# A change to a kernel

A Trainium2 kernel in Tile. Each change is traced through the code before it is run; then its result is given, and at the end why.

## The inputs

From the reference program:

~~~python
D_MODEL = 1024
BATCH = 1
SEQ = 1024
DEPTH = 1
HEAD_DIM = 64
MIX_WIDTH = D_MODEL
A_HEADS = MIX_WIDTH // (2 * HEAD_DIM)
A_KV_HEADS = max(1, A_HEADS // 4)
B_HEADS = MIX_WIDTH // HEAD_DIM - A_HEADS
A_WIDTH = A_HEADS * HEAD_DIM
A_KV_WIDTH = A_KV_HEADS * HEAD_DIM
B_WIDTH = B_HEADS * HEAD_DIM
IN_WIDTH = A_WIDTH + 2 * A_KV_WIDTH + 3 * B_WIDTH
IN_SPLITS = (A_WIDTH, A_WIDTH + A_KV_WIDTH, A_WIDTH + 2 * A_KV_WIDTH,
             A_WIDTH + 2 * A_KV_WIDTH + B_WIDTH, A_WIDTH + 2 * A_KV_WIDTH + 2 * B_WIDTH)
ROPE_THETA = 10000.0
GRID_W = 64
Q_BLOCK = 128
DILATED_PATTERNS = ((128, 1), (512, 4), (2048, 16))
SUBSEQ_BLOCK = 64
N_GROUPS = 4
EXPERTS_PER_GROUP = 8
N_EXPERTS = N_GROUPS * EXPERTS_PER_GROUP
TOP_K = 2
D_EXPERT = D_MODEL // 2
MOE_BLOCK = 512
EPS = 1e-6
NEG_INF = -1e30
kernel_name = "hymba_axial_gqa_longnet_hmoe_encoder"
_drawn_inputs = setup_inputs
def setup_inputs(seed: int = 0) -> dict:
    key = jax.random.key(seed)
    ks = jax.random.split(key, 20)
    f32 = jnp.float32
    def nrm(k, shape, scale):
        return jax.random.normal(k, shape, f32) * scale
    def gain(k, shape):
        return 1.0 + 0.02 * jax.random.normal(k, shape, f32)
    return {
        "x": jax.random.normal(ks[0], (BATCH, SEQ, D_MODEL), f32),
        "norm1_g": gain(ks[1], (DEPTH, D_MODEL)),
        "w_in": nrm(ks[2], (DEPTH, D_MODEL, IN_WIDTH), D_MODEL ** -0.5),
        "q_norm_g": gain(ks[3], (DEPTH, HEAD_DIM)),
        "k_norm_g": gain(ks[4], (DEPTH, HEAD_DIM)),
        "out_norm_a_g": gain(ks[5], (DEPTH, A_WIDTH)),
        "out_norm_b_g": gain(ks[6], (DEPTH, B_WIDTH)),
        "w_out": nrm(ks[7], (DEPTH, MIX_WIDTH, D_MODEL), MIX_WIDTH ** -0.5),
        "norm2_g": gain(ks[8], (DEPTH, D_MODEL)),
        "router_group_w": nrm(ks[9], (DEPTH, D_MODEL, N_GROUPS), D_MODEL ** -0.5),
        "router_group_b": nrm(ks[10], (DEPTH, N_GROUPS), 0.01),
        "router_expert_w": nrm(ks[11], (DEPTH, D_MODEL, N_EXPERTS), D_MODEL ** -0.5),
        "router_expert_b": nrm(ks[12], (DEPTH, N_EXPERTS), 0.01),
        "w_gate": nrm(ks[13], (DEPTH, N_EXPERTS, D_MODEL, D_EXPERT), D_MODEL ** -0.5),
        "w_up": nrm(ks[14], (DEPTH, N_EXPERTS, D_MODEL, D_EXPERT), D_MODEL ** -0.5),
        "w_down": nrm(ks[15], (DEPTH, N_EXPERTS, D_EXPERT, D_MODEL), D_EXPERT ** -0.5),
        "final_norm_g": gain(ks[16], (D_MODEL,)),
    }
def setup_inputs(seed=0):
    import zlib
    import numpy as np
    out = dict(_drawn_inputs(seed))
    spreads = {}
    factors = {'q_norm_g': 2.941,
     'k_norm_g': 3.447,
     'out_norm_a_g': 3.767,
     'out_norm_b_g': 3.562,
     'norm2_g': 2.99,
     'router_group_b': 4.781,
     'router_expert_b': 5.988,
     'final_norm_g': 2.862}
    for name, (base, spread) in spreads.items():
        noise = np.random.default_rng([zlib.crc32(name.encode()), seed]).standard_normal(out[name].shape)
        drawn = base * np.exp(spread * noise) if base else spread * noise
        out[name] = __import__('jax').numpy.asarray(drawn.astype(out[name].dtype))
    for name, factor in factors.items():
        out[name] = (out[name] * factor).astype(out[name].dtype)
    return out
~~~

## The kernel

This version passes the check below. Parts that the changes do not touch are left out, as marked.

~~~python
import math
from contextlib import ExitStack
import numpy as np
import concourse.bass as bass
import concourse.tile as tile
from concourse import mybir
from concourse.bass import ds
from concourse._compat import with_exitstack
F32 = mybir.dt.float32
F32R = mybir.dt.float32r
BF = mybir.dt.bfloat16
I32 = mybir.dt.int32
U32 = mybir.dt.uint32
AF = mybir.ActivationFunctionType
OP = mybir.AluOpType
AX = mybir.AxisListType
P = 128
S = 1024
D = 1024
NT = S // P
HD = 64
NE = 32
FE = 512
EPS = 1e-6
NEG = -1e30
FAR = 1 << 20
RATE = 2.4
RATE_O = 1.5
RA = 3
RC = 17
KR = 5
PAT = (1, 0, 1, 1, 1, 1, 1, 0)
RB = 6
MAXC = 1024
def _window(j):
    return min(max(128 * j - 64, 0), S - 256)
def _tables():
    p = np.arange(P)
    tok = 128 * np.arange(NT)[None, :] + p[:, None]
    def inv_freq(dim):
        e = np.arange(0, dim, 2, dtype=np.float32) / np.float32(dim)
        return np.float32(1.0) / np.power(10000.0, e.astype(np.float64)).astype(np.float32)
    def rot(ang):
        c, s = np.cos(ang.astype(np.float64)), np.sin(ang.astype(np.float64))
        return np.concatenate([c, c, -s, s], -1).astype(np.float32)
    fa, fb = inv_freq(32), inv_freq(64)
    row, col = (tok // 64).astype(np.float32), (tok % 64).astype(np.float32)
    tab_a = rot(np.concatenate([row[..., None] * fa, col[..., None] * fa], -1))
    tab_b = rot(tok.astype(np.float32)[..., None] * fb)
    def add(mult):
        return np.where(mult == 2, 8 * math.log(2.0), np.where(mult == 1, 0.0, NEG)).astype(np.float32)
    q = np.arange(256)
    cls = []
    for t in range(2):
        k = 128 * t + p
        near = np.abs(k[:, None] - q[None, :]) <= 64
        same = (k[:, None] - q[None, :]) % 4 == 0
        cls.append(add(near.astype(int) + same))
    band = []
    for j in (0, 1, 1, 7):
        near = np.abs((128 * j + p)[:, None] - (_window(j) + q)[None, :]) <= 64
        band.append(add(near.astype(int)))
    masks = np.stack(cls + band, 1)
    eye = np.eye(P, dtype=np.float32)
    tri = (p[:, None] < p[None, :]).astype(np.float32)
    small = np.zeros((P, 64), np.float32)
    small[:, 0:32] = np.arange(32)
    small[:, 32] = 128.0 * (1 + p // 32)
    small[:, 33] = 128.0 * (5 + p // 32)
    small[:, 34] = p % 32
    small[:, 35] = p
    small[:, 36:60] = -0.5
    small[:, 60:64] = p[:, None] // 32 == np.arange(4)
    slots = np.broadcast_to(np.arange(P, dtype=np.float32), (P, P))
    mats = np.concatenate([eye, tri, small, slots], 1)
    back = (p[None, None, :] == 4 * (p % 32)[:, None, None] + np.arange(4)[None, :, None]).astype(np.float32)
    return {"tab_a": tab_a, "tab_b": tab_b, "masks": masks.astype(np.float32), "mats": mats, "back": back}
def _dram(t, offset, ap):
    return bass.AP(tensor=t.tensor, offset=t.offset + offset, ap=ap)
def _all(t, n, offset=0):
    return _dram(t, offset, [[0, P], [1, n]])
def _tokens(t, j):
    return t[0, P * j:P * j + P]
@with_exitstack
def tile_encoder(ctx, tc, I, out, dbg=None):
    nc = tc.nc
    V, A, G, T = nc.vector, nc.scalar, nc.gpsimd, nc.tensor
    def act(o, i, f=AF.Copy, **kw):
        A.activation(o, i, f, **kw)
    def rstd(o, ss, n):
        G.tensor_scalar(o, ss, 1.0 / n, EPS, op0=OP.mult, op1=OP.add)
        return G.tensor_tensor(o, o, small[:, 36:36 + o.shape[1]], op=OP.pow).ins
    def split(hi, lo, src, eng=None):
        act(hi, src)
        (eng or V).tensor_tensor(lo, src, hi, op=OP.subtract)
    def dump(name, ap, b=None):
        if dbg is not None and name in dbg:
            d = dbg[name]
            nc.sync.dma_start(d if b is None else d[:, 512 * b:512 * b + 512], ap)
    const = ctx.enter_context(tc.tile_pool(name="const", bufs=1))
    dram = ctx.enter_context(tc.tile_pool(name="dram", bufs=1, space=bass.MemoryType.DRAM))
    psum = {}
    def banks_for(stack, **bufs):
        psum.clear()
        pool = stack.enter_context(tc.tile_pool(name="psum", bufs=1, space=bass.MemoryType.PSUM))
        for tag, n in bufs.items():
            psum[tag] = (pool, n)
    def bank(tag, shape, dt=F32, name=None):
        pool, n = psum[tag]
        return pool.tile(shape, dt, tag=tag, name=name or f"ps_{tag}", bufs=n)
    mats = const.tile([P, 448], F32, name="mats")
    A.dma_start(mats, I["mats"])
    eye, tri, small, slots = mats[:, 0:128], mats[:, 128:256], mats[:, 256:320], mats[:, 320:448]
    eyer = const.tile([P, P], F32R, name="eyer")
    V.tensor_copy(eyer, eye)
    trib = const.tile([P, P], BF, name="trib")
    V.tensor_copy(trib, tri)
    oneb = const.tile([P, P], BF, name="oneb")
    V.memset(oneb, 1.0)
    bq_d = dram.tile([8, P, NT, 3 * HD], F32, name="bq_d")
    bk_d = dram.tile([8, P, NT, 2 * HD], F32, name="bk_d")
    bv_d = dram.tile([S, 512], F32, name="bv_d")
    xn_d = dram.tile([S, D], F32, name="xn_d")
    y_d = dram.tile([S, D], F32, name="y_d")
    slot_d = [dram.tile([MAXC * NE, 2], I32, name=f"slot_d{i}") for i in range(4)]
    more_d = dram.tile([256, 4], I32, name="more_d")
    count = const.tile([1, 1], I32, name="count")
    proj = ctx.enter_context(tc.tile_pool(name="proj", bufs=1))
    q_a = proj.tile([P, NT, 512], F32, name="q_a")
# ... lines 130 to 133 left out
    inp = inx.enter_context(tc.tile_pool(name="inp", bufs=1, side="right"))
    inp2 = inx.enter_context(tc.tile_pool(name="inp2", bufs=3, side="right"))
    u_hi = [inp.tile([P, 8, P], F32R, name=f"uh{j}") for j in range(NT)]
    u_lo = [inp.tile([P, 8, P], F32R, name=f"ul{j}") for j in range(NT)]
    tab_b = inp.tile([P, NT, 128], F32, name="tab_b")
    tab_q = inp.tile([P, NT, 128], F32, name="tab_q")
    kst = att.enter_context(tc.tile_pool(name="kst", bufs=2))
# ... lines 141 to 144 left out
    def load_chunk(n):
        w_raw[n] = []
        for kk in range(4):
            raw = inp2.tile([P, 2, 256], F32, name="raw", bufs=5)
            nc.sync.dma_start(raw, _dram(I["w_in"], kk * 256 * 2304 + chunks[n][2],
                                         [[2304, P], [P * 2304, 2], [1, 256]]))
            w_raw[n].append(raw)
    def split_chunk(n):
        w_in[n] = []
        for kk in range(4):
            wh = inp2.tile([P, 2, 256], F32R, name="wih", bufs=6)
            wl = inp2.tile([P, 2, 256], F32R, name="wil", bufs=6)
            split(wh, wl, w_raw[n][kk])
            w_in[n].append((wh, wl))
    def rotary(q, tab, tmp):
        heads = q.shape[2]
        t = tmp.rearrange("p (j h a d) -> p j h a d", j=2, a=2, d=32)[:, :, :heads]
        for j in range(2):
            qv = q[:, j].rearrange("p h (a d) -> p h a d", a=2)
            for a in range(2):
                s = tab[:, j, None, 64 + 32 * a:96 + 32 * a].to_broadcast([P, heads, 32])
                V.tensor_tensor(t[:, j, :, a], qv[:, :, 1 - a], s, op=OP.mult)
        for j in range(2):
            c = tab[:, j, None, 0:64].to_broadcast([P, heads, HD])
            V.tensor_tensor(q[:, j], q[:, j], c, op=OP.mult)
            V.tensor_tensor(q[:, j], q[:, j], t[:, j].rearrange("p h a d -> p h (a d)"), op=OP.add)
    def norm_rotary(q, tab):
        heads = q.shape[2]
        tmp = inp2.tile([P, 512], F32, name="rot", bufs=1)
        t = tmp.rearrange("p (j h d) -> p j h d", j=2, d=HD)[:, :, :heads]
        r = inp2.tile([P, 2, 8], F32, name="rq")
        rv = r.rearrange("p n (j h) -> p n j h", j=2)[:, :, :, :heads]
        for j in range(2):
            G.tensor_tensor(t[:, j], q[:, j], q[:, j], op=OP.mult)
            V.tensor_reduce(rv[:, 0, j], t[:, j], axis=AX.X, op=OP.add)
            rstd(rv[:, 1, j], rv[:, 0, j], HD)
        rotary(q, tab, tmp)
        for j in range(2):
            V.tensor_tensor(q[:, j], q[:, j], rv[:, 1, j, :, None].to_broadcast([P, heads, HD]), op=OP.mult)
    def job(n, jp):
        ps = bank("ip", [P, 2, 256])
        for k in range(8):
# ... lines 187 to 192 left out
            yield
        what, c0, _ = chunks[n]
        js = slice(2 * jp, 2 * jp + 2)
        if what == "kv":
            act(kv_a[:, js], ps)
            norm_rotary(kv_a[:, js, 0:128].rearrange("p j (h d) -> p j h d", d=HD), tab_k[:, js])
        elif what == "qa":
            act(q_a[:, js, c0:c0 + 256], ps)
            norm_rotary(q_a[:, js, c0:c0 + 256].rearrange("p j (h d) -> p j h d", d=HD), tab_q[:, js])
        else:
            t = inp2.tile([P, 2, 256], F32, name="stage", bufs=2)
            act(t, ps)
            if what < 2:
                tmp = inp2.tile([P, 512], F32, name="rot", bufs=1)
                rotary(t.rearrange("p j (h d) -> p j h d", d=HD), tab_b[:, js], tmp)
            if what == 2:
                nc.sync.dma_start(bv_d[256 * jp:256 * jp + 256, c0:c0 + 256].rearrange("(j p) c -> p j c", p=P), t)
            else:
                th = inp2.tile([P, 2, 256], F32R, name="sth", bufs=1)
                tl = t.bitcast(F32R)
                split(th, tl, t)
                for part, src in enumerate((th, th, tl) if what == 0 else (tl, th)):
                    to = (bq_d, bk_d)[what][c0 // 64:c0 // 64 + 4, :, js, HD * part:HD * part + HD]
                    for jj in range(2):
                        nc.sync.dma_start(to[:, :, jj].rearrange("h p d -> p h d"),
                                          src[:, jj].bitcast(F32).rearrange("p (h d) -> p h d", d=HD))
        yield
    def run(g):
        for _ in g:
            pass
    def flipped(dst, src, rows):
        for b in range(2):
            ps = bank("x", [P, 4, P], F32R)
            for i in range(4):
                T.transpose(ps[:rows, i], src[:, 4 * b + i], eyer)
            act(dst[:rows, 512 * b:512 * b + 512].rearrange("p (j i) -> p j i", j=4), ps[:rows])
            yield
    def keys(src, kst, tmp):
        st = tmp.tile([P, NT, 2, HD], F32R, name="k_st", bufs=1)
        split(st[:, :, 0], st[:, :, 1], src)
        k2 = kst.tile([P, S], F32R, name="k2")
        k1 = kst.tile([66, S], F32R, name="k1")
        with tc.issue_after(rows_x[NT - 1][2]):
            G.memset(k1[64:66].bitcast(F32), 1.0)
        yield from flipped(k2, st.rearrange("p j a d -> p j (a d)"), P)
        act(k1[0:64], k2[0:64])
        yield
        return k2, k1
    def queries(src, qst):
        qh = qst.tile([P, NT, 2, HD], F32R, name="q_st", bufs=1)
        ql = qst.tile([P, NT, 66], F32R, name="ql_st")
        act(qh, src[:, :, None, :].to_broadcast([P, NT, 2, HD]))
        V.tensor_tensor(ql[:, :, 0:64], src, qh[:, :, 0], op=OP.subtract)
        q2 = qst.tile([P, S], F32R, name="q2")
        yield from flipped(q2, qh.rearrange("p j a d -> p j (a d)"), P)
        return q2, ql
    def shifts(ql, m, qst):
        t = qst.tile([P, NT], F32, name="negm")
        V.tensor_scalar(t, m, -1.0, None, op0=OP.mult)
        V.tensor_copy(ql[:, :, 64], t)
        V.tensor_tensor(ql[:, :, 65], t, ql[:, :, 64], op=OP.subtract)
        q1 = qst.tile([66, S], F32R, name="q1")
        yield from flipped(q1, ql, 66)
        return q1
    first = ExitStack()
    f1 = first.enter_context(tc.tile_pool(name="f1", bufs=1))
    f2 = first.enter_context(tc.tile_pool(name="f2", bufs=2))
    tab_k = f1.tile([P, NT, 128], F32, name="tab_k")
    kv_a = f1.tile([P, NT, 256], F32, name="kv_a")
    g1 = f1.tile([P, D], F32, name="g1")
    rows_x = {}
    def first_sums(j):
        x = f2.tile([P, D], F32, name="x", bufs=3)
        nc.sync.dma_start(x, _tokens(I["x"], j))
        ss = f2.tile([P, 2], F32, name="ss", bufs=3)
        junk = f2.tile([P, D], BF, name="junk", bufs=1)
        act(junk, x, AF.Square, accum_out=ss[:, 0:1])
        rows_x[j] = x, ss, rstd(ss[:, 1:2], ss[:, 0:1], D)
# ... lines 271 to 275 left out
    gq = f1.tile([P, 4, HD], F32, name="gq")
# ... lines 277 to 279 left out
    for j in range(NT):
# ... lines 281 to 285 left out
        u = f2.tile([P, D], F32, name="u")
# ... lines 287 to 292 left out
        if j == 1:
            split_chunk(0)
            with tc.issue_after(rows_x[2][2]):
                for n in range(2):
                    for a in range(2):
                        G.tensor_copy(gq[:, 2 * n + 1, 32 * a:32 * a + 32], gq[:, 2 * n, 32 - 32 * a:64 - 32 * a])
                G.tensor_tensor(tab_k, tab_q, gb[:, 1][:, None, :].to_broadcast([P, NT, 128]), op=OP.mult)
                G.tensor_tensor(tab_q, tab_q, gb[:, 0][:, None, :].to_broadcast([P, NT, 128]), op=OP.mult)
        if j % 2:
            run(job(0, j // 2))
    load_chunk(1)
    split_chunk(1)
    init = f1.tile([P, NE * MAXC // P, 2], I32, name="init")
    with tc.issue_after(rows_x[NT - 1][2]):
        G.memset(init, 0)
        G.iota(init[:, :, 0], pattern=[[1, NE * MAXC // P]], base=FAR, channel_multiplier=NE * MAXC // P)
        for t in slot_d:
            G.dma_start(t.rearrange("(p i) f -> p i f", p=P), init)
    kv = {}
    def prepare_keys():
        for g in range(2):
            k2, k1 = yield from keys(kv_a[:, :, 64 * g:64 * g + 64], kst, f1)
            v = kst.tile([P, NT, P], F32R, name="v_st")
            split(v[:, :, 0:64], v[:, :, 64:128], kv_a[:, :, 128 + 64 * g:192 + 64 * g])
            kv[g] = k2, k1, v
            yield
# ... lines 319 to 324 left out
    dump("kv_a", kv_a)
    first.close()
    def rest_of_projection():
        for n in range(2, 9):
            if n not in w_raw:
                load_chunk(n)
            split_chunk(n)
            if n + 1 < 9:
                load_chunk(n + 1)
            for jp in range(4):
                yield from job(n, jp)
    turn = [0]
    def weights(p, s, pp, share):
        ph = pp.tile([P, 512], F32R, name="ph", bufs=3)
        pl = pp.tile([P, 512], F32R, name="pl", bufs=3)
        act(p, s, AF.Exp, scale=0.125)
        act(ph, p)
        turn[0] += share
        e = V
        if turn[0] >= 1:
            e, turn[0] = G, turn[0] - 1
        e.tensor_tensor(pl, p, ph, op=OP.subtract)
        return ph, pl
    def attend(n, stages, steps, ahead, pace):
        state, at = {}, {}
        def stage(k, h):
            state[h] = yield from stages[k](h, state.get(h))
        def advance(g, times):
            for _ in range(times):
                if next(g, g) is g:
                    return False
            return True
# ... lines 357 to 378 left out
    qst = att.enter_context(tc.tile_pool(name="qst", bufs=2))
    pp = att.enter_context(tc.tile_pool(name="pp", bufs=2))
    onef = const.tile([P, 2], F32, name="onef")
    V.memset(onef, 1.0)
    eye2 = const.tile([P, HD], F32, name="eye2")
    V.tensor_tensor(eye2, eye[:, 0:64], eye[:, 64:128], op=OP.add)
    def prepare_a(h, _):
        k2, k1, v = kv[h // 4]
        q2, ql = yield from queries(q_a[:, :, 64 * h:64 * h + 64], qst)
        m2 = qst.tile([P, NT, 2], F32, name="m2")
# ... lines 389 to 394 left out
        m = qst.tile([P, NT], F32, name="m")
# ... lines 396 to 398 left out
    def steps_a(h, state):
# ... lines 400 to 402 left out
        for b in range(2):
            qs = slice(512 * b, 512 * b + 512)
            st = {}
            def front(kt, qs=qs, st=st):
# ... lines 407 to 410 left out
                p = pp.tile([P, 512], F32, name="p", bufs=3)
# ... lines 412 to 414 left out
                elif kt == 1:
                    st["s"] = pp.tile([P, 512], F32, name="psum")
                    G.tensor_tensor(st["s"], st["p"], p, op=OP.add)
                else:
                    G.tensor_tensor(st["s"], st["s"], p, op=OP.add)
            def back(kt, b=b, st=st):
                if kt == 0:
# ... lines 422 to 426 left out
                if kt == NT - 1:
                    o = pp.tile([P, 512], F32, name="o")
# ... lines 429 to 433 left out
                    r = pp.tile([P, 4], F32, name="rden")
                    V.reciprocal(r, ps[:, :, 64])
                    V.tensor_tensor(q_a[:, 4 * b:4 * b + 4, 64 * h:64 * h + 64], ps[:, :, 0:64],
                                    r[:, :, None].to_broadcast([P, 4, HD]), op=OP.mult)
            todo += [(lambda kt=kt, f=front: f(kt), lambda kt=kt, f=back: f(kt)) for kt in range(NT)]
        return todo
# ... lines 440 to 442 left out
    while side is not None:
        next(turns, None)
        due += RATE
        while due >= 1:
            due -= 1
            if next(side, side) is side:
                side = None
                break
    inx.close()
    obp = ctx.enter_context(tc.tile_pool(name="obp", bufs=1, side="right"))
    o_b = [obp.tile([P, 2, 512], F32, name=f"o_b{i}") for i in range(4)]
    attb = ExitStack()
    kst2 = attb.enter_context(tc.tile_pool(name="kst2", bufs=3, side="right"))
    qst2 = attb.enter_context(tc.tile_pool(name="qst2", bufs=2, side="right"))
    pp2 = attb.enter_context(tc.tile_pool(name="pp2", bufs=2, side="right"))
    mcon = attb.enter_context(tc.tile_pool(name="mcon", bufs=1, side="right"))
    masks = mcon.tile([P, 6, 256], F32, name="masks")
    A.dma_start(masks, I["masks"])
    mask_c, mask_w = masks[:, 0:2], masks[:, 2:6]
    back_m = mcon.tile([P, 4, P], F32, name="back")
    A.dma_start(back_m, I["back"])
    own = small[:, 60:64]
    groups = {0: (0, 0, 448), 1: (3, 320, 512), 2: (6, 704, 320)}
    k_st = [mcon.tile([P, NT, 2 * HD], F32R, name=f"k_st{i}") for i in range(2)]
    q_st = [mcon.tile([P, NT, 3 * HD + 2], F32R, name=f"q_st{i}") for i in range(2)]
    k1s = [mcon.tile([66, S], F32R, name=f"k1_{i}") for i in range(2)]
    v_ws = [mcon.tile([P, NT, 65], F32, name=f"v_w{i}") for i in range(2)]
    v_cs = [mcon.tile([P, 4, 2, 65], F32, name=f"v_c{i}") for i in range(2)]
# ... lines 471 to 476 left out
    def prepare_b(h, _):
# ... lines 478 to 482 left out
        k2 = kst2.tile([P, S], F32R, name="k2")
        yield from flipped(k2, k, P)
        q2 = qst2.tile([P, S], F32R, name="q2", bufs=3)
        yield from flipped(q2, q[:, :, 0:128], P)
        mc = qst2.tile([P, 4, 2], F32, name="mc", bufs=3)
        junk = qst2.tile([P, 256], F32, name="junk", bufs=1)
        for c in range(4):
# ... lines 490 to 492 left out
            for t in range(2):
                V.tensor_tensor_reduce(junk, ps[:, t], mask_c[:, t], 1.0, NEG, op0=OP.add, op1=OP.max,
                                       accum_out=mc[:, c, t:t + 1])
            yield
        return k2, q2, mc
    def finish_b(h, state):
# ... lines 499 to 503 left out
        mw = qst2.tile([P, NT], F32, name="mw")
        junk = qst2.tile([P, 256], F32, name="junk", bufs=1)
        mx = qst2.tile([P, 4, 4, 2], F32, name="mx")
        V.tensor_tensor(mx, mc[:, :, None, :].to_broadcast([P, 4, 4, 2]),
                        own[:, None, :, None].to_broadcast([P, 4, 4, 2]), op=OP.mult)
        pm = bank("x", [P, 4, 2])
        for c in range(4):
            T.matmul(pm, back_m[:, c], mx[:, c], start=(c == 0), stop=(c == 3))
        m = qst2.tile([P, NT], F32, name="m")
        V.tensor_copy(m.rearrange("p (t i) -> p t i", t=2), pm.rearrange("p i t -> p t i"))
        yield
        for j0 in range(0, NT, 2):
# ... lines 516 to 519 left out
            for t in range(2):
                w = 0 if j0 + t == 0 else 3 if j0 + t == NT - 1 else 1
                V.tensor_tensor_reduce(junk, ps[:, t], mask_w[:, w], 1.0, NEG, op0=OP.add, op1=OP.max,
                                       accum_out=mw[:, j0 + t:j0 + t + 1])
            yield
# ... lines 525 to 528 left out
        t = qst2.tile([P, NT], F32, name="negm")
        V.tensor_tensor(m, m, mw, op=OP.max)
        V.tensor_scalar(t, m, -1.0, None, op0=OP.mult)
        V.tensor_copy(q[:, :, 192], t)
        V.tensor_tensor(q[:, :, 193], t, q[:, :, 192], op=OP.subtract)
        q1 = qst2.tile([66, S], F32R, name="q1")
        yield from flipped(q1, q[:, :, 128:194], 66)
        return k2, k1, q2, q1, v_w, v_c
    def steps_b(h, state):
        k2, k1, q2, q1, v_w, v_c = state
        st = {}
        def masked(ps, mask):
            p = pp2.tile([P, 512], F32, name="p", bufs=3)
            V.tensor_tensor(p, ps.rearrange("p a b -> p (a b)"), mask.rearrange("p a b -> p (a b)"), op=OP.add)
            act(p, p, AF.Exp, scale=0.125)
            return p
        def front_c(c):
            ps = bank("b", [P, 2, 256])
            for t in range(2):
                ks = slice(512 * t + c, 512 * t + 512, 4)
                T.matmul(ps[:, t], k2[:, ks], q2[:, c::4], start=True, stop=False)
                T.matmul(ps[:, t], k1[:, ks], q1[:, c::4], start=False, stop=True)
            st["c", c] = masked(ps, mask_c)
        def back_c(c):
            if c == 0:
                st["o"] = pp2.tile([65, S], F32, name="ob", bufs=2)
            if c % 2 == 0:
                st["po"] = bank("ip", [P, 2, 256])
            po, cc = st["po"], c % 2
            p = st["c", c]
            for t in range(2):
                T.matmul(po[0:65, cc], v_c[:, c, t], p[:, 256 * t:256 * t + 256], start=(cc == 0 and t == 0),
                         stop=(t == 1), skip_group_check=True)
            if cc:
                act(st["o"].rearrange("p (i c) -> p c i", c=4)[:, c - 1:c + 1], po[0:65])
        def front_w(j0):
            ps = bank("b", [P, 2, 256])
            for t in range(2):
                j, w0 = j0 + t, _window(j0 + t)
                T.matmul(ps[:, t], k2[:, P * j:P * j + P], q2[:, w0:w0 + 256], start=True, stop=False)
                T.matmul(ps[:, t], k1[:, P * j:P * j + P], q1[:, w0:w0 + 256], start=False, stop=True)
            w = 0 if j0 == 0 else 2 if j0 == NT - 2 else 1
            st["w", j0] = masked(ps, mask_w[:, w:w + 2])
        def back_w(j0):
            p = st["w", j0]
            o = st["o"]
            for t in range(2):
# ... lines 576 to 583 left out
                if end:
                    V.tensor_tensor(o[:, b0:b0 + nb], o[:, b0:b0 + nb], po[0:65, 0:nb], op=OP.add)
            if j0 == NT - 2:
                for b in range(2):
# ... lines 588 to 590 left out
                    r = pp2.tile([P, 4], F32, name="rden")
                    V.reciprocal(r, ps[:, :, 64])
                    for i in range(2):
                        V.tensor_tensor(o_b[2 * b + i][:, :, 64 * h:64 * h + 64], ps[:, 2 * i:2 * i + 2, 0:64],
                                        r[:, 2 * i:2 * i + 2, None].to_broadcast([P, 2, HD]), op=OP.mult)
        return [(lambda c=c: front_c(c), lambda c=c: back_c(c)) for c in range(4)] + \
            [(lambda j=j: front_w(j), lambda j=j: back_w(j)) for j in range(0, NT, 2)]
# ... lines 598 to 600 left out
    dump("o_a", q_a)
    att.close()
    outb = ctx.enter_context(tc.tile_pool(name="outb", bufs=1))
    h_b = outb.tile([P, NT, 512], F32, name="h_b")
    raw_a = ctx.enter_context(tc.tile_pool(name="raw_a", bufs=RA))
    wo = ExitStack()
    wop = wo.enter_context(tc.tile_pool(name="wo", bufs=4))
    wk = wo.enter_context(tc.tile_pool(name="wk", bufs=2))
    w_out, raws = [], {}
    g_o = wk.tile([P, D], F32, name="g_o", bufs=1)
    def load_out(k):
        raws[k] = raw_a.tile([P, D], F32, name="raw")
        nc.sync.dma_start(raws[k], I["w_out"][0, P * k:P * k + P])
    def split_out(k):
        wh = wop.tile([P, D], F32R, name="woh")
        wl = wop.tile([P, D], F32R, name="wol")
        split(wh, wl, raws[k])
        w_out.append((wh, wl))
    def turned(o, i, tag):
        on = wk.tile([P, 512], F32, name="on")
        ss = wk.tile([P, 2], F32, name="ss2")
# ... lines 622 to 624 left out
        o_hi = wk.tile([P, 4, P], F32R, name="o_hi")
        o_lo = wk.tile([P, 4, P], F32R, name="o_lo")
# ... lines 627 to 631 left out
    def half_product(i, o, ps, b):
        for k in range(4):
            wh, wl = w_out[4 * i + k]
            for n, (lhs, rhs) in enumerate(((o[0], wh), (o[0], wl), (o[1], wh))):
                T.matmul(ps, lhs[:, k], rhs[:, 512 * b:512 * b + 512], start=(k == 0 and n == 0),
                         stop=(k == 3 and n == 2))
            yield
    def first_half():
# ... lines 640 to 649 left out
        for j in range(NT):
            x = [wk.tile([P, 512], F32, name="x2") for _ in range(2)]
# ... lines 652 to 657 left out
            for b, h in enumerate((q_a, h_b)):
                ps = bank("d", [P, 512])
                yield from half_product(0, now, ps, b)
                V.tensor_tensor(h[:, j], ps, x[b], op=OP.add)
        for k in range(4, 8):
            split_out(k)
# ... lines 664 to 670 left out
    run(more)
    attb.close()
    mixers.close()
    nraw = [-1]
    freed = []
    for i in range(4):
        freed += [t[:, 2 * i:2 * i + 2] for t in (q_a, h_b)] + ([o_b[i]] if i else [])
    NU = RA + RC + len(freed) + RB
    def raw_unit():
        nraw[0] += 1
        n = nraw[0] % NU
        if n < RC:
            return raw_c.tile([P, D], F32, name="rawc")
        if n < RC + RA:
            return raw_a.tile([P, D], F32, name="raw")
        if n < RC + RA + 11:
            return freed[n - RC - RA].rearrange("p a f -> p (a f)")
        return raw_b.tile([P, D], F32, name="rawb")
    def load_unit(e, i):
        raw = raw_unit()
        if i < 8:
            t, to = I[("w_gate", "w_up")[i % 2]][0], raw.rearrange("p (a f) -> p a f", a=2)
            rows = slice(P * (i // 2 * 2), P * (i // 2 * 2 + 2))
        else:
            t, to, rows = I["w_down"][0], raw, slice(P * (i - 8), P * (i - 7))
        if isinstance(e, int):
            t = t[e, rows]
        else:
            t = t[ds(e, 1), rows].rearrange("o r f -> (o r) f")
        nc.sync.dma_start(to, t.rearrange("(a p) f -> p a f", p=P) if i < 8 else t)
        return raw
    order = []
# ... lines 703 to 711 left out
    def load_until(n):
        for e, i in order[len(units):n]:
            units[e, i] = load_unit(e, i)
    lst = ctx.enter_context(tc.tile_pool(name="lst", bufs=1, side="right"))
    raw_c = ctx.enter_context(tc.tile_pool(name="raw_c", bufs=RC, side="right"))
    with tc.tile_pool(name="rt", bufs=1, side="right") as rt, \
            tc.tile_pool(name="wo2", bufs=2, side="right") as wo2, ExitStack() as st:
        banks_for(st, a=2, b=3, c=1, d=1, s=1)
        g2 = rt.tile([P, D], F32, name="g2")
        A.dma_start(g2, _all(I["norm2_g"], D))
        wr = rt.tile([P, 8, 36], F32, name="wr")
        A.dma_start(wr[:, :, 0:4], I["router_group_w"][0].rearrange("(k p) n -> p k n", p=P))
        A.dma_start(wr[:, :, 4:36], I["router_expert_w"][0].rearrange("(k p) n -> p k n", p=P))
        gk = rt.tile([P, 8], F32, name="gk")
        A.dma_start(gk, I["norm2_g"][0].rearrange("(k p) -> p k", p=P))
        G.tensor_tensor(wr, wr, gk[:, :, None].to_broadcast([P, 8, 36]), op=OP.mult)
        br = rt.tile([P, 36], F32, name="br")
        A.dma_start(br[:, 0:4], _all(I["router_group_b"], 4))
        A.dma_start(br[:, 4:36], _all(I["router_expert_b"], 32))
        cum = rt.tile([P, NE], BF, name="cum")
        V.memset(cum, 0.0)
        iota = small[:, 0:32]
        tiles = {}
        def mixed(j):
            tiles[j] = turned(o_b[j // 2][:, j % 2], 1, "a")
        def projected(j):
            o = tiles[j]
            ss = wo2.tile([P, 8], F32, name="ss3")
            h = (q_a[:, j], h_b[:, j])
            xn = wo2.tile([P, D], F32, name="xn")
            for b in range(2):
                bs = slice(512 * b, 512 * b + 512)
                ps = bank("b", [P, 512])
                run(half_product(1, o, ps, b))
                V.tensor_tensor(h[b], ps, h[b], op=OP.add)
                act(xn[:, bs], h[b], AF.Square, accum_out=ss[:, 4 + b:5 + b])
            V.tensor_tensor(ss[:, 6:7], ss[:, 4:5], ss[:, 5:6], op=OP.add)
            rstd(ss[:, 7:8], ss[:, 6:7], D)
            for b in range(2):
                bs = slice(512 * b, 512 * b + 512)
                V.scalar_tensor_tensor(xn[:, bs], h[b], ss[:, 7:8], g2[:, bs], op0=OP.mult, op1=OP.mult)
            nc.sync.dma_start(xn_d[P * j:P * j + P], xn)
            for b in range(2):
                nc.sync.dma_start(y_d[P * j:P * j + P, 512 * b:512 * b + 512], h[b])
            tiles[j] = h, ss
        def routed(j):
            h, ss = tiles[j]
            xt = wo2.tile([P, 8, P], F32, name="xt", bufs=1)
            for b in range(2):
                ps = bank("a", [P, 4, P])
                for k in range(4):
                    T.transpose(ps[:, k], h[b][:, k * P:k * P + P], eye)
                act(xt[:, 4 * b:4 * b + 4], ps)
            ps = bank("c", [P, 36])
            for k in range(8):
                T.matmul(ps, xt[:, k], wr[:, k], start=(k == 0), stop=(k == 7))
            lg = wo2.tile([P, 4 + 4 + 32], F32, name="lg")
            V.memset(lg[:, 4:8], NEG)
            for a, b in ((0, 4), (4, 36)):
                V.scalar_tensor_tensor(lg[:, 2 * a:b + a], ps[:, a:b], ss[:, 7:8], br[:, a:b], op0=OP.mult, op1=OP.add)
            top = wo2.tile([P, 8], F32, name="top")
            at = wo2.tile([P, 8], U32, name="at")
            V.max(top, lg[:, 0:8])
            V.max_index(at, top, lg[:, 0:8])
            r = wo2.tile([P, 16], F32, name="r")
            e4 = wo2.tile([P, 8], F32, name="e4")
            V.tensor_scalar(r[:, 0:1], top[:, 0:1], -1.0, None, op0=OP.mult)
            act(e4[:, 0:4], lg[:, 0:4], AF.Exp, bias=r[:, 0:1], accum_out=r[:, 1:2])
            V.tensor_copy(r[:, 3:4], at[:, 0:1])
            V.tensor_scalar(e4[:, 4:8], iota[:, 0:4], r[:, 3:4], 1.0, op0=OP.is_equal, op1=OP.subtract)
            V.tensor_scalar(e4[:, 4:8], e4[:, 4:8], -NEG, None, op0=OP.mult)
            le = wo2.tile([P, 4, 8], F32, name="le")
            V.tensor_tensor(le, lg[:, 8:40].rearrange("p (g e) -> p g e", g=4),
                            e4[:, 4:8, None].to_broadcast([P, 4, 8]), op=OP.add)
            le = le.rearrange("p g e -> p (g e)")
            top2 = wo2.tile([P, 8], F32, name="top2")
            at2 = wo2.tile([P, 8], U32, name="at2")
            V.max(top2, le)
            V.max_index(at2, top2, le)
            V.tensor_copy(r[:, 4:6], at2[:, 0:2])
            oh = wo2.tile([P, 2, NE], F32, name="oh")
            for k in range(2):
                V.tensor_scalar(oh[:, k], iota, r[:, 4 + k:5 + k], None, op0=OP.is_equal)
            ob = wo2.tile([P, NE], BF, name="ohb")
            V.tensor_tensor(ob, oh[:, 0], oh[:, 1], op=OP.add)
            pc = bank("d", [P, NE])
            T.matmul(pc, trib, ob, start=True, stop=False)
            T.matmul(pc, oneb, cum, start=False, stop=True)
            V.tensor_tensor(cum, cum, ob, op=OP.add)
            V.reciprocal(r[:, 2:3], r[:, 1:2])
            V.tensor_tensor(r[:, 7:8], top2[:, 1:2], top2[:, 0:1], op=OP.subtract)
            act(r[:, 6:7], r[:, 7:8], AF.Exp)
            V.tensor_scalar(r[:, 7:8], r[:, 6:7], 1.0, None, op0=OP.add)
            V.reciprocal(r[:, 7:8], r[:, 7:8])
            V.tensor_tensor(r[:, 8:9], r[:, 7:8], r[:, 2:3], op=OP.mult)
            V.tensor_tensor(r[:, 9:10], r[:, 8:9], r[:, 6:7], op=OP.mult)
            V.tensor_scalar(r[:, 10:11], small[:, 35:36], -1.0, float(S - P * j), op0=OP.mult, op1=OP.add)
            for k in range(2):
                tmp = wo2.tile([P, NE], F32, name="tmp")
                V.scalar_tensor_tensor(tmp, pc, 1.0, oh[:, k], op0=OP.mult, op1=OP.mult,
                                       accum_out=r[:, 12 + k:13 + k])
                put = wo2.tile([P, P], F32, name="put")
                V.tensor_scalar(put, slots, r[:, 12 + k:13 + k], None, op0=OP.is_equal)
                what = wo2.tile([P, 2, NE], F32, name="what")
                for n, col in enumerate((10, 8 + k)):
                    V.tensor_scalar(what[:, n], oh[:, k], r[:, col:col + 1], None, op0=OP.mult)
                T.matmul(first_at, put, what.rearrange("p a b -> p (a b)"), start=(j == 0 and k == 0),
                         stop=(j == NT - 1 and k == 1), skip_group_check=True)
            ent = lst.tile([P, 2, 2], I32, name="ent", bufs=NT)
            idx = lst.tile([P, 2], I32, name="idx", bufs=NT)
            V.tensor_scalar(ent[:, :, 0], small[:, 35:36].to_broadcast([P, 2]), float(P * j), None, op0=OP.add)
            V.tensor_copy(ent.bitcast(F32)[:, :, 1], r[:, 8:10])
            V.scalar_tensor_tensor(idx, r[:, 12:14], float(NE), r[:, 4:6], op0=OP.mult, op1=OP.add)
            tiles[j] = ent, idx
            dump(f"r{j}", r[:, 0:10])
            for b in range(2):
                dump(f"h{j}", h[b], b)
            dump(f"idx{j}", idx)
        def listed(j):
            ent, idx = tiles[j]
            for k in range(2):
                G.indirect_dma_start(out=slot_d[2 * (j % 2) + k][:, :],
                                     out_offset=bass.IndirectOffsetOnAxis(ap=idx[:, k:k + 1], axis=0),
                                     in_=ent[:, k], in_offset=None)
        load_until(RC)
        first_at = bank("s", [P, 2 * NE])
        mixed(0)
        for j in range(NT):
            if j + 1 < NT:
                mixed(j + 1)
            projected(j)
            if j + 1 == NT:
                wo.close()
                raw_b = ctx.enter_context(tc.tile_pool(name="raw_b", bufs=RB))
            if j:
                routed(j - 1)
                listed(j - 1)
            if j and j % 2 == 0:
                load_until(RC + RA + 3 * j // 2 - 1)
        x_g = o_b[0].rearrange("p a f -> p (a f)")
        G.memset(x_g, 0.0)
        routed(NT - 1)
        load_until(NU)
        rows = lst.tile([P, NE], I32, name="rows")
        gate = lst.tile([P, NE], F32, name="gate")
        V.tensor_scalar(rows, first_at[:, 0:NE], -1.0, float(S), op0=OP.mult, op1=OP.add)
        V.tensor_copy(gate, first_at[:, NE:2 * NE])
        cum4 = lst.tile([P, 4, NE], BF, name="cum4")
        V.tensor_copy(cum4, cum[:, None, :].to_broadcast([P, 4, NE]))
    moe = ExitStack()
    banks_for(moe, a=2, b=2, c=2, d=2)
    ex = moe.enter_context(tc.tile_pool(name="ex", bufs=2))
    wpart = moe.enter_context(tc.tile_pool(name="wpart", bufs=3))
    def list_blocks():
        pn = bank("a", [P, 8])
        T.matmul(pn[:, 0:1], cum4.rearrange("p a b -> p (a b)"), oneb[:, 0:1], start=True, stop=True)
        full = lst.tile([P, 2], F32, name="full")
        fullb = lst.tile([P, 2], BF, name="fullb")
        n1 = lst.tile([P, 1], F32, name="n1")
        V.tensor_copy(n1, pn[:, 0:1])
        V.tensor_tensor(full, n1.to_broadcast([P, 2]), small[:, 32:34], op=OP.is_gt)
        V.tensor_copy(fullb, full)
        pn = bank("a", [P, 8])
        T.matmul(pn[:, 0:2], trib, fullb, start=True, stop=False, skip_group_check=True)
        T.matmul(pn[:, 1:2], oneb, fullb[:, 0:1], start=False, stop=False, skip_group_check=True)
        T.matmul(pn[:, 2:3], oneb, fullb[:, 0:1], start=False, stop=False, skip_group_check=True)
        T.matmul(pn[:, 2:3], oneb, fullb[:, 1:2], start=False, stop=True, skip_group_check=True)
        V.tensor_copy(count, pn[0:1, 2:3])
        mrow = lst.tile([P, 2], F32, name="mrow")
        far = lst.tile([P, 1], F32, name="far")
        V.tensor_scalar(far, small[:, 35:36], float(FAR), None, op0=OP.add)
        V.scalar_tensor_tensor(mrow, full, 0.0, far.to_broadcast([P, 2]), op0=OP.is_equal, op1=OP.mult)
        mi = lst.tile([P, 2], I32, name="mi")
        V.tensor_tensor(mi, mrow, pn[:, 0:2], op=OP.add)
        ment = lst.tile([P, 2, 4], I32, name="ment")
        V.memset(ment, 0)
        for b in range(2):
            V.tensor_copy(ment[:, b, 0:1], small[:, 32 + b:33 + b])
            V.tensor_copy(ment[:, b, 1:2], small[:, 34:35])
            G.indirect_dma_start(out=more_d[:, :], out_offset=bass.IndirectOffsetOnAxis(ap=mi[:, b:b + 1], axis=0),
                                 in_=ment[:, b], in_offset=None, bounds_check=255, oob_is_err=False)
    def merged(t, n):
        rows = ex.tile([P, n], I32, name="rows", bufs=1)
        gate = ex.tile([P, n], F32, name="gate", bufs=1)
        V.tensor_reduce(rows, t.rearrange("p t n f -> p n f t")[:, :, 0], axis=AX.X, op=OP.min)
        V.tensor_reduce(gate, t.bitcast(F32).rearrange("p t n f -> p n f t")[:, :, 1], axis=AX.X, op=OP.max)
        return rows, gate
    def load_rows(rows):
        G.indirect_dma_start(out=x_g, out_offset=None, in_=xn_d[:, :],
                             in_offset=bass.IndirectOffsetOnAxis(ap=rows, axis=0),
                             bounds_check=S - 1, oob_is_err=False)
        return x_g
    def parts(raw):
        wh = wpart.tile([P, D], F32R, name="wh")
        wl = wpart.tile([P, D], F32R, name="wl")
        split(wh, wl, raw)
        return wh, wl
    def rows_in(xg):
        x_hi = ex.tile([P, 8, P], F32R, name="x_hi")
        x_lo = ex.tile([P, 8, P], F32R, name="x_lo")
        for b in range(2):
            ps = bank("a", [P, 4, P])
            for k in range(4):
                T.transpose(ps[:, k], xg[:, (4 * b + k) * P:(4 * b + k + 1) * P], eye)
            split(x_hi[:, 4 * b:4 * b + 4], x_lo[:, 4 * b:4 * b + 4], ps)
        return x_hi, x_lo, bank("b", [P, 512]), bank("c", [P, 512])
    def gate_up(st, u):
        x_hi, x_lo, pg, pu = st
        for n in range(8):
            wh, wl = parts(u[n])
            for i, (lhs, rhs) in enumerate(((x_hi, wh), (x_lo, wh), (x_hi, wl))):
                for a in range(2):
                    k = 2 * (n // 2) + a
                    T.matmul((pg, pu)[n % 2], lhs[:, k], rhs[:, 512 * a:512 * a + 512],
                             start=(k == 0 and i == 0), stop=(k == 7 and i == 2))
            yield
    def hidden(st):
        pg, pu = st[2:]
        sg = ex.tile([P, FE], F32, name="sg", bufs=1)
        act(sg, pg, AF.Silu)
        V.tensor_tensor(sg, sg, pu, op=OP.mult)
        return sg
    def down(sg, rows, gate, u):
        ps = bank("a", [P, 4, P])
        for k in range(4):
            T.transpose(ps[:, k], sg[:, P * k:P * k + P], eye)
        h_hi = ex.tile([P, 4, P], F32R, name="h_hi", bufs=1)
        h_lo = ex.tile([P, 4, P], F32R, name="h_lo", bufs=1)
        split(h_hi, h_lo, ps)
        yield
        py = [bank("d", [P, 512]) for _ in range(2)]
        for k in range(4):
            w = parts(u(k))
            for i, (lhs, n) in enumerate(((h_hi, 0), (h_lo, 0), (h_hi, 1))):
                for b in range(2):
                    T.matmul(py[b], lhs[:, k], w[n][:, 512 * b:512 * b + 512],
                             start=(k == 0 and i == 0), stop=(k == 3 and i == 2))
            yield
        y = ex.tile([P, D], F32, name="y", bufs=1)
        for b in range(2):
            act(y[:, 512 * b:512 * b + 512], py[b], scale=gate)
        G.indirect_dma_start(out=y_d[:, :], out_offset=bass.IndirectOffsetOnAxis(ap=rows, axis=0),
                             in_=y, in_offset=None, bounds_check=S - 1, oob_is_err=False, compute_op=OP.add)
        yield
    with tc.manual_schedule(engines={mybir.EngineType.PE}):
        before, st = iter(()), rows_in(load_rows(rows[:, 0:1]))
        listed(NT - 1)
        for e in range(NE):
            load_until(max(20 + 12 * e, NU))
            u = [units.get((e, i)) for i in range(8)]
            for n, _ in enumerate(gate_up(st, u)):
                for _ in range(PAT[n]):
                    next(before, None)
                if n == KR and e + 1 < NE:
                    coming = rows_in(load_rows(rows[:, e + 1:e + 2]))
            run(before)
            before = down(hidden(st), rows[:, e:e + 1], gate[:, e:e + 1], lambda k, e=e: units[e, 8 + k])
            st = coming
        load_until(len(order))
        run(before)
    list_blocks()
    gf = raw_c.tile([P, D], F32, name="rawc")
    nc.sync.dma_start(gf, _all(I["final_norm_g"], D))
    n = nc.values_load(count[0:1, 0:1], min_val=0, max_val=224, skip_runtime_bounds_check_because="counted")
    with tc.For_i(0, n, 1) as i:
        at = ex.tile([1, 4], I32, name="at")
        nc.sync.dma_start(at, more_d[ds(i, 1)])
        eng = (mybir.EngineType.SP, mybir.EngineType.Pool)
        first = nc.values_load(at[0:1, 0:1], engines=eng, min_val=0, max_val=MAXC - P,
                               skip_runtime_bounds_check_because="counted")
        e = nc.values_load(at[0:1, 1:2], engines=eng, min_val=0, max_val=NE - 1,
                           skip_runtime_bounds_check_because="counted")
        u = [load_unit(e, i) for i in range(12)]
        some = ex.tile([P, 4, 1, 2], I32, name="some", bufs=1)
        for i, t in enumerate(slot_d):
            G.dma_start(some[:, i], t.rearrange("(s e) f -> s e f", e=NE)[ds(first, P), ds(e, 1)])
        rows, gate = merged(some, 1)
        st = rows_in(load_rows(rows[:, 0:1]))
        run(gate_up(st, u))
        run(down(hidden(st), rows[:, 0:1], gate[:, 0:1], lambda k: u[8 + k]))
    moe.close()
    with tc.tile_pool(name="fin", bufs=4) as fin:
        for j in range(NT):
            ya = fin.tile([P, D], F32, name="ya")
            yb = fin.tile([P, D], BF, name="yb", bufs=1)
            nc.sync.dma_start(ya, y_d[P * j:P * j + P])
            ss = fin.tile([P, 2], F32, name="ss4")
            act(yb, ya, AF.Square, accum_out=ss[:, 0:1])
            rstd(ss[:, 1:2], ss[:, 0:1], D)
            V.scalar_tensor_tensor(ya, ya, ss[:, 1:2], gf, op0=OP.mult, op1=OP.mult)
            nc.sync.dma_start(_tokens(out, j), ya)
_INS = ["x", "norm1_g", "w_in", "q_norm_g", "k_norm_g", "out_norm_a_g", "out_norm_b_g", "w_out", "norm2_g",
        "router_group_w", "router_group_b", "router_expert_w", "router_expert_b", "w_gate", "w_up", "w_down",
        "final_norm_g"]
def kernel(**inputs):
    import concourse.bacc as bacc
    from concourse.bass_utils import run_bass_kernel_spmd
    nc = bacc.Bacc("TRN2", target_bir_lowering=False, num_devices=1)
    arrays = {n: np.ascontiguousarray(inputs[n]) for n in _INS}
    arrays.update(_tables())
    I = {}
    feed = {}
    for n, a in arrays.items():
        feed[f"in_{n}"] = a
        I[n] = nc.dram_tensor(f"in_{n}", a.shape, mybir.dt.from_np(a.dtype), kind="ExternalInput").ap()
    out = nc.dram_tensor("out", (1, S, D), F32, kind="ExternalOutput").ap()
    with tile.TileContext(nc, schedule_with_timeline_sim=True) as tc:
        tile_encoder(tc, I, out)
    r = run_bass_kernel_spmd(nc, [feed], core_ids=[0])
    return r.results[0]["out"]
~~~

## The check

Each version is built for the chip and then run in the instruction-level simulator with its race detector on. The run must end, and the outputs must be finite and agree with the reference within bounds. A version can fail by a data race, a semaphore race, a deadlock, NaN or inf, wrong values, a read of memory that it has not written, or a refusal by the build. The simulator fills memory that was never written with NaN and refuses most reads of bytes that still belong to an earlier tile. Tile gives a tile its slot at its first write; tiles of one tag take their slots in the order in which the code first writes them, while other ready work may be reordered; a deadlock over slots is found when the kernel is built. The race detector takes semaphore waits and drains, with what follows from them, as order. Queue order serves between TensorE's matmuls and transposes, except in the row-tile case below; on another engine it does not order a compute instruction's write after an earlier compute instruction's read, whatever the distance. It also counts as data races, when nothing orders them, two engines on one PSUM bank and 32-partition quadrant, reads included; two matmuls from different row tiles of one tiling mode into one bank and quadrant; and two Pool instructions in which different Q7 cores both read or both write the same 16 partitions, the cores being counted from each operand's start partition. A wait on an engine's compute instruction covers its earlier compute instructions. Most reads of SBUF or PSUM bytes last written under another tensor's name are refused, padding included.

## Change 1, to the kernel above

~~~diff
--- before.py
+++ after.py
@@ -25,12 +25,14 @@
 NEG = -1e30
 FAR = 1 << 20
 RATE = 2.4
+NX = 4
+JV = 6
 RATE_O = 1.5
 RA = 3
-RC = 17
+RC = 16
 KR = 5
 PAT = (1, 0, 1, 1, 1, 1, 1, 0)
-RB = 6
+RB = 7
 MAXC = 1024
 def _window(j):
     return min(max(128 * j - 64, 0), S - 256)
@@ -756,7 +758,7 @@
             tiles[j] = h, ss
         def routed(j):
             h, ss = tiles[j]
-            xt = wo2.tile([P, 8, P], F32, name="xt", bufs=1)
+            xt = wo2.tile([P, 8, P], F32, name="xt")
             for b in range(2):
                 ps = bank("a", [P, 4, P])
                 for k in range(4):
@@ -778,8 +780,7 @@
             V.tensor_scalar(r[:, 0:1], top[:, 0:1], -1.0, None, op0=OP.mult)
             act(e4[:, 0:4], lg[:, 0:4], AF.Exp, bias=r[:, 0:1], accum_out=r[:, 1:2])
             V.tensor_copy(r[:, 3:4], at[:, 0:1])
-            V.tensor_scalar(e4[:, 4:8], iota[:, 0:4], r[:, 3:4], 1.0, op0=OP.is_equal, op1=OP.subtract)
-            V.tensor_scalar(e4[:, 4:8], e4[:, 4:8], -NEG, None, op0=OP.mult)
+            V.tensor_scalar(e4[:, 4:8], iota[:, 0:4], r[:, 3:4], NEG, op0=OP.not_equal, op1=OP.mult)
             le = wo2.tile([P, 4, 8], F32, name="le")
             V.tensor_tensor(le, lg[:, 8:40].rearrange("p (g e) -> p g e", g=4),
                             e4[:, 4:8, None].to_broadcast([P, 4, 8]), op=OP.add)
@@ -811,16 +812,16 @@
                 V.scalar_tensor_tensor(tmp, pc, 1.0, oh[:, k], op0=OP.mult, op1=OP.mult,
                                        accum_out=r[:, 12 + k:13 + k])
                 put = wo2.tile([P, P], F32, name="put")
-                V.tensor_scalar(put, slots, r[:, 12 + k:13 + k], None, op0=OP.is_equal)
+                (V if j >= JV else G).tensor_scalar(put, slots, r[:, 12 + k:13 + k], None, op0=OP.is_equal)
                 what = wo2.tile([P, 2, NE], F32, name="what")
                 for n, col in enumerate((10, 8 + k)):
-                    V.tensor_scalar(what[:, n], oh[:, k], r[:, col:col + 1], None, op0=OP.mult)
+                    (V if j >= JV else G).tensor_scalar(what[:, n], oh[:, k], r[:, col:col + 1], None, op0=OP.mult)
                 T.matmul(first_at, put, what.rearrange("p a b -> p (a b)"), start=(j == 0 and k == 0),
                          stop=(j == NT - 1 and k == 1), skip_group_check=True)
             ent = lst.tile([P, 2, 2], I32, name="ent", bufs=NT)
             idx = lst.tile([P, 2], I32, name="idx", bufs=NT)
-            V.tensor_scalar(ent[:, :, 0], small[:, 35:36].to_broadcast([P, 2]), float(P * j), None, op0=OP.add)
-            V.tensor_copy(ent.bitcast(F32)[:, :, 1], r[:, 8:10])
+            G.tensor_scalar(ent[:, :, 0], small[:, 35:36].to_broadcast([P, 2]), float(P * j), None, op0=OP.add)
+            G.tensor_copy(ent.bitcast(F32)[:, :, 1], r[:, 8:10])
             V.scalar_tensor_tensor(idx, r[:, 12:14], float(NE), r[:, 4:6], op0=OP.mult, op1=OP.add)
             tiles[j] = ent, idx
             dump(f"r{j}", r[:, 0:10])
@@ -840,16 +841,14 @@
             if j + 1 < NT:
                 mixed(j + 1)
             projected(j)
-            if j + 1 == NT:
-                wo.close()
-                raw_b = ctx.enter_context(tc.tile_pool(name="raw_b", bufs=RB))
             if j:
                 routed(j - 1)
-                listed(j - 1)
             if j and j % 2 == 0:
                 load_until(RC + RA + 3 * j // 2 - 1)
         x_g = o_b[0].rearrange("p a f -> p (a f)")
         G.memset(x_g, 0.0)
+        wo.close()
+        raw_b = ctx.enter_context(tc.tile_pool(name="raw_b", bufs=RB))
         routed(NT - 1)
         load_until(NU)
         rows = lst.tile([P, NE], I32, name="rows")
@@ -955,7 +954,6 @@
         yield
     with tc.manual_schedule(engines={mybir.EngineType.PE}):
         before, st = iter(()), rows_in(load_rows(rows[:, 0:1]))
-        listed(NT - 1)
         for e in range(NE):
             load_until(max(20 + 12 * e, NU))
             u = [units.get((e, i)) for i in range(8)]
@@ -965,11 +963,14 @@
                 if n == KR and e + 1 < NE:
                     coming = rows_in(load_rows(rows[:, e + 1:e + 2]))
             run(before)
+            if e < NT:
+                listed(e)
+            if e == NT:
+                list_blocks()
             before = down(hidden(st), rows[:, e:e + 1], gate[:, e:e + 1], lambda k, e=e: units[e, 8 + k])
             st = coming
         load_until(len(order))
         run(before)
-    list_blocks()
     gf = raw_c.tile([P, D], F32, name="rawc")
     nc.sync.dma_start(gf, _all(I["final_norm_g"], D))
     n = nc.values_load(count[0:1, 0:1], min_val=0, max_val=224, skip_runtime_bounds_check_because="counted")
@@ -990,7 +991,7 @@
         run(gate_up(st, u))
         run(down(hidden(st), rows[:, 0:1], gate[:, 0:1], lambda k: u[8 + k]))
     moe.close()
-    with tc.tile_pool(name="fin", bufs=4) as fin:
+    with tc.tile_pool(name="fin", bufs=8) as fin:
         for j in range(NT):
             ya = fin.tile([P, D], F32, name="ya")
             yb = fin.tile([P, D], BF, name="yb", bufs=1)
~~~

### Trace

1. The hunks, in order.
- Constants: `NX` is added and used in no printed line; `JV = 6` picks an engine; `RC` 17 to 16, `RB` 6 to 7 (pools `raw_c`, `raw_b`).
- `xt` loses `bufs=1` and takes the two slots of `wo2`.
- Two VectorE instructions on `e4[:, 4:8]` become one, with `not_equal` and `mult`.
- `put` and `what` move to GpSimd for j < 6; both writes of `ent` move to GpSimd for every j.
- `listed(j - 1)` leaves the router loop; `wo.close()` and the opening of `raw_b` move after the loop.
- `listed(e)` for e = 0..7 and `list_blocks()` at e = 8 move into the expert loop (tags `ent`, `idx`, PSUM tag `a`, `slot_d`, `more_d`, `count`).
- `fin` goes from 4 to 8 slots.

2. The ring of weight units. `freed` holds 2 + 3 + 3 + 3 = 11 entries, matching `RC + RA + 11`. `NU` was 3 + 17 + 11 + 6 = 37 and is 3 + 16 + 11 + 7 = 37. Units 0..15 are `rawc`, 16..18 `raw`, 19..29 `freed`, 30..36 `rawb`. Is a freed tile overwritten too early?
- j = 2: `load_until(21)` reaches units 19 and 20, `q_a[:, 0:2]` and `h_b[:, 0:2]`; `routed(0)` and `routed(1)` precede it.
- j = 4: `load_until(24)` adds rows 2:4 and `o_b[1]`, after `routed(3)`.
- j = 6: `load_until(27)` adds rows 4:6 and `o_b[2]`, after `routed(5)`.

The bound moves with `RC`, so each overwrite follows its last reader. `raw_unit` first names `raw_b` at unit 30, in `load_until(NU)`, which is below the new opening line. The list `order` is built in lines left out.

3. Space. A unit is 1024 × 4 = 4096 bytes per partition. `raw_c` shrinks by 4096 and `xt` (8 × 128 × 4 = 4096) gains one slot, so the router phase is level. `raw_b` grows to 28672 bytes and opens after `wo.close()`, which releases `woh` and `wol` alone at 2 × 4 × 4096 = 32768 bytes. In the expert phase `raw_b` gains the 4096 that `raw_c` loses. `fin` grows by four `ya` slots, 16384 bytes, after `moe.close()`. That close releases `wpart` (2 × 3 × 4096 = 24576) and `x_hi`, `x_lo` (16384), plus `y`, `sg`, `h_hi`, `h_lo` (10240): 51200 bytes. The new `fin` needs 32768 + 2048 + 8 × 32 = 35072, which fits in the released bytes.

4. The later `wo.close()`. `routed(6)` and the memset of `x_g` now come before it. In SBUF, `routed` allocates from `wo2` and `lst` only, and `o_b[0]` is in `obp`. Nothing from `wop` or `wk` is used after the close, since `projected(7)` is the last reader of `w_out`.

5. The group mask. Before: `is_equal` minus 1 gives 0 or -1, times 1e30 gives 0 or -1e30. After: `not_equal` gives 0 for the chosen group and 1 elsewhere, times `NEG` gives -0.0 or -1e30. Adding -0.0 to a logit leaves it unchanged. The scalar `r[:, 3:4]` is written by the `tensor_copy` just above on VectorE, a read after write that Tile tracks. Whether the build takes `not_equal` on VectorE, the Trainium skill does not say.

6. The operands moved to GpSimd. The Trainium skill, page "PSUM — Partial Sum Buffer", states that GpSimd can neither read nor write PSUM. `put`, `slots`, `r`, `what`, `oh`, `small` and `ent` are all SBUF tiles; the reads of `pc` and `first_at` stay on VectorE. Every operand starts at partition 0 over 128 partitions, so in any two of these Pool instructions the same core serves the same 16 partitions and the detector's Pool rule is not met between them. `r[:, 12 + k]` comes from the VectorE `accum_out` above, and `r[:, 8:11]` from VectorE; these become cross-engine dependencies on a tile, for which Tile places semaphores.

7. Instruction forms on GpSimd. The new forms are `is_equal` and `mult` with a pointer scalar, and an fp32 `add` with an int32 output. `rstd` uses `G.tensor_scalar` with immediates only, which settles none of these. The Trainium skill does not say whether they are accepted, so this stays open as a build risk. The values are 128j + p, at most 1023, exact in fp32 and int32. The two writes to `ent` touch alternate words, columns 0 and 1.

8. Slots of `put` and `what`, two each. For j = 0, k = 0 and 1 fill both slots; j = 1, k = 0 takes slot 0 once the matmul into `first_at` has read it. At j = 6 the writer changes to VectorE and the release works alike. Each matmul depends only on its own `put` and `what`, so no cycle forms. The `start` flag and the bank of tag `s` are untouched.

9. Deferred `listed`. Does `tiles[e]` still hold the lists? `routed(j)` ends with `tiles[j] = ent, idx`, and no later call rewrites entry j. Both tags have `bufs=NT`, eight slots for eight tiles, in `lst`, which is entered on `ctx` and stays open. So `listed(0)` to `listed(7)` read live data. They scatter into `slot_d[2 * (j % 2) + k]`, filled earlier from `init`; j = 0, 2, 4, 6 share a tile and Tile orders those writes. The only reader is the `For_i` body, traced after the expert loop. The scatters removed from the router loop read only `ent` and `idx` and write `slot_d`, so no wait for the data of another buffer leaves with them.

10. `list_blocks()` at e = 8, inside the manual TensorE order. PSUM tag `a` has two slots. The order of allocation is: A1, A2 (`rows_in` for expert 9 at n = 5), with the `ps` of `down(7)` taken at n = 0; then `pn` first and second; then `ps` of `down(8)` at n = 0 of e = 9; then `rows_in` for expert 10.
- The first `pn` needs a slot freed by the `split` of an earlier bank, all traced before it.
- It is released by `V.tensor_copy(n1, pn[:, 0:1])`.
- The second is released by the copy into `count` and the add into `mi`. These need `full`, `far`, `mrow` and the four matmuls, none traced later.

No instruction depends on a later TensorE instruction, so the fixed order cannot block. `st` holds banks `b` and `c` only, and `hidden(st)` reads them after the inserted matmuls without sharing a bank. The inputs `cum4`, `trib`, `oneb` are written before the loop. `count` and `more_d` are read after it.

11. The final loop. Eight `ya` and eight `ss4` slots serve j = 0..7 with no reuse; `yb` keeps one slot. Each load of `y_d` follows the accumulating scatters traced earlier.

12. Weighing. No race, cycle, stale read or changed value follows from the printed lines. The riskiest new access is the second `pn` held in tag `a` amid the expert pipeline; `V.tensor_tensor(mi, mrow, pn[:, 0:2], op=OP.add)` releases it with only earlier inputs. Next is the late read of `ent` and `idx`, closed by `bufs=NT`. What stays open is a refusal of the GpSimd forms or of `not_equal` at build time, possible but supported by no line. The forecast is a pass.

Verdict before the run: it passes the check (chance of passing: 72 in 100).

### Result

The version passed the check.

## Why change 1 passed

A near version was refused by the build:

~~~text
ValueError: Not enough space for pool "wo2" with 19.4375 kb per partition, max_allocated=0 in MemoryType.SB. There was 18.125 kb per partition left
  Pool allocated at kernel.py:719
  line 1020, in kernel: tile_encoder(tc, I, out)
~~~

From that version to this one:

~~~diff
--- before.py
+++ after.py
@@ -26,11 +26,12 @@
 FAR = 1 << 20
 RATE = 2.4
+NX = 4
 JV = 6
 RATE_O = 1.5
 RA = 3
-RC = 17
+RC = 16
 KR = 5
 PAT = (1, 0, 1, 1, 1, 1, 1, 0)
-RB = 6
+RB = 7
 MAXC = 1024
 def _window(j):
@@ -841,7 +842,4 @@
                 mixed(j + 1)
             projected(j)
-            if j + 1 == NT:
-                wo.close()
-                raw_b = ctx.enter_context(tc.tile_pool(name="raw_b", bufs=RB))
             if j:
                 routed(j - 1)
@@ -850,4 +848,6 @@
         x_g = o_b[0].rearrange("p a f -> p (a f)")
         G.memset(x_g, 0.0)
+        wo.close()
+        raw_b = ctx.enter_context(tc.tile_pool(name="raw_b", bufs=RB))
         routed(NT - 1)
         load_until(NU)
~~~

The deciding place is SBUF space in the router phase. Dropping `bufs=1` from `xt` gives it the two slots of `wo2`, one more tile of 8 × 128 × 4 = 4096 bytes per partition. The line that pays for it is `RC = 16`: `raw_c` opens just before `rt` and `wo2`, and holds one 4096-byte unit fewer.

The near version kept `RC = 17` and was refused: "wo2" needed 19.4375 kb with 18.125 kb left, 1.3125 kb short. One `rawc` slot fewer likely leaves 22.125 kb, a margin of 2.6875 kb. In the kernel before the change, `bufs=1` on `xt` protected the same lines: `wo2` would need 15.4375 kb. The rule is the message's: a pool must fit in what the open pools leave. A refused build gives no program for a chip.

`RB = 7` keeps `NU` at 3 + 16 + 11 + 7 = 37. `raw_b` is first named at unit 30, in `load_until(NU)`, after `wo.close()`. The near diff also moves those two lines; no run of `RC = 16` without that move is shown. The simulator pass does not show how the new GpSimd forms behave on a chip.

The trace in hindsight. Step 3 decided it: the 4096 bytes that `raw_c` gives up offset the second `xt` slot, the margin the near version lacked, though step 12 ranked the second `pn` and the late reads of `ent` and `idx` as riskier. Step 10 holds, though it names A1 and A2 before the bank of `down(7)`: `down(7)` takes its bank at n = 0, before `rows_in` at n = 5, so the two `pn` reuse the slots of A1 and A2; both are still freed by earlier `split` calls. Step 2 rested on `order`, left out. The pass settles steps 5 and 7: the build accepts `not_equal` and the GpSimd forms.

To carry over. When a change drops `bufs=1` from a tile and so adds a slot to a pool, check that the pool still fits in what the open pools leave, or that one of them gives up the missing bytes, here through `RC`. Where that pool feeds a ring of units, recount the ring total (`NU`) afterwards.
